# Single-tile output staging with all stores on the sync queue, the last tile woven into a spent input buffer, and a reworked semaphore teardown

A Trainium2 kernel in Tile, reviewed for correctness before it was run.

## The reference

~~~python
import numpy as np
def setup_inputs():
    batch, seq, dim = 32, 256, 1024
    return {
        "x": np.random.randn(batch, seq, dim).astype(np.float32),
        "y": np.random.randn(batch, seq, dim).astype(np.float32),
    }
def reference(x: np.ndarray, y: np.ndarray) -> np.ndarray:
    batch, seq, dim = x.shape
    result = np.zeros((batch, seq, dim * 2), dtype=np.float32)
    result[..., 0::2] = x
    result[..., 1::2] = y
    return result.astype(np.float32)
import numpy as _np_drawn
_drawn = setup_inputs
def setup_inputs():
    _np_drawn.random.seed(255864058)
    return _drawn()
~~~

## The kernel before

This version passed the check below.

~~~python
import concourse.bass as bass
import concourse.tile as tile
from concourse import mybir
def _interleave(nc, x, y, out):
    P = 128
    W = 8192
    H = W // 2
    total = 1
    for s in x.shape:
        total *= s
    n = total // (P * W)
    assert n * P * W == total
    def rows(ap, names, k):
        flat = ap.rearrange("b s d -> (b s d)")
        return flat[k * names : (k + 1) * names].rearrange("(p w) -> p w", p=P)
    fp32 = mybir.dt.float32
    xt = [nc.alloc_sbuf_tensor(f"xt{b}", [P, W], fp32).ap() for b in (0, 1)]
    yt = [nc.alloc_sbuf_tensor(f"yt{b}", [P, W], fp32).ap() for b in (0, 1)]
    ot = [nc.alloc_sbuf_tensor(f"ot{b}", [P, W], fp32).ap() for b in (0, 1)]
    xsem = [nc.alloc_semaphore(f"xsem{b}") for b in (0, 1)]
    hsem = nc.alloc_semaphore("hsem")
    ysem = [nc.alloc_semaphore(f"ysem{b}") for b in (0, 1)]
    woven = nc.alloc_semaphore("woven")
    osem = [nc.alloc_semaphore(f"osem{b}") for b in (0, 1)]
    xs = [rows(x, P * W, k) for k in range(n)]
    ys = [rows(y, P * W, k) for k in range(n)]
    os_ = [rows(out, 2 * P * W, k) for k in range(n)]
    nc.sync.dma_start(out=xt[0][:, :H], in_=xs[0][:, :H]).then_inc(xsem[0], 16)
    nc.scalar.dma_start(out=xt[0][:, H:], in_=xs[0][:, H:]).then_inc(hsem, 16)
    for k in range(n):
        b = k % 2
        if k >= 2:
            nc.sync.wait_ge(woven, 4 * (k - 2) + 3)
        if k:
            nc.sync.dma_start(out=xt[b], in_=xs[k]).then_inc(xsem[b], 16)
        if k >= 2:
            nc.sync.wait_ge(woven, 4 * (k - 2) + 4)
        nc.sync.dma_start(out=yt[b], in_=ys[k]).then_inc(ysem[b], 16)
    for k in range(n):
        b = k % 2
        for h in (0, 1):
            c = slice(h * H, (h + 1) * H)
            if h == 0:
                nc.vector.wait_ge(xsem[b], 16 * (k // 2 + 1))
            elif k == 0:
                nc.vector.wait_ge(hsem, 16)
            if k:
                nc.vector.wait_ge(osem[h], 16 * k)
            nc.vector.tensor_copy(out=ot[h][:, 0::2], in_=xt[b][:, c]).then_inc(woven, 1)
            if h == 0:
                nc.vector.wait_ge(ysem[b], 16 * (k // 2 + 1))
            nc.vector.tensor_copy(out=ot[h][:, 1::2], in_=yt[b][:, c]).then_inc(woven, 1)
    for k in range(n):
        for h in (0, 1):
            nc.scalar.wait_ge(woven, 4 * k + 2 * h + 2)
            nc.scalar.dma_start(
                out=os_[k][:, h * W : (h + 1) * W], in_=ot[h]
            ).then_inc(osem[h], 16)
    nc.scalar.wait_ge(osem[0], 16 * n)
    used = sorted(s.num for s in [*xsem, hsem, *ysem, woven, osem[0]])
    assert used == list(range(used[0], used[-1] + 1)), used
    nc.scalar.sem_clear(range(used[0], used[-1] + 1))
    nc.tensor.nop(nofuse=True).wait_op(osem[1], 16 * n, "sem-ge").then_inc(
        osem[1], -16 * n
    )
def kernel_body(tc, x, y, out):
    nc = tc.nc
    tc.close()
    tc.compile()
    _interleave(nc, x, y, out)
    blocks = nc.main_func.blocks
    for engine in (mybir.EngineType.SP, mybir.EngineType.Activation):
        opening = blocks[0].instructions
        at, moved = next(
            (b, i)
            for b in blocks[1:]
            for i in b.instructions
            if i.engine == engine and i.opcode == "DMACopy"
        )
        assert not (moved.sync_info and moved.sync_info.on_wait)
        body = at.instructions
        body.remove(moved)
        gate = next(
            n
            for n, i in enumerate(opening)
            if i.engine == engine and i.opcode == "Drain"
        )
        opening.insert(gate, moved)
        at.instructions = body
        blocks[0].instructions = opening
_INS = ['x', 'y']
_OUTS = [((32, 256, 2048), 'float32')]
def kernel(**inputs):
    import numpy as _np
    import concourse.bacc as _bacc
    import concourse.tile as _tile
    from concourse import mybir as _mybir
    from concourse.bass_utils import run_bass_kernel_spmd as _run
    nc = _bacc.Bacc("TRN2", target_bir_lowering=False, num_devices=1)
    arrays, args = {}, []
    for name in _INS:
        a = _np.ascontiguousarray(inputs[name])
        if a.dtype.kind in "iu":
            a = a.astype(_np.int64)
        arrays[f"in_{name}_dram"] = a
        args.append(nc.dram_tensor(f"in_{name}_dram", a.shape, _mybir.dt.from_np(a.dtype), kind="ExternalInput").ap())
    for i, (shape, dtype) in enumerate(_OUTS):
        dt = _mybir.dt.from_np(_np.dtype(dtype))
        args.append(nc.dram_tensor(f"out_{i}_dram", shape, dt, kind="ExternalOutput").ap())
    with _tile.TileContext(nc) as tc:
        kernel_body(tc, *args)
    r = _run(nc, [arrays], core_ids=[0])
    got = tuple(r.results[0][f"out_{i}_dram"] for i in range(len(_OUTS)))
    return got[0]
~~~

## The change

The rewrite places each x tile beside its y tile in one double-buffered `pair` and weaves both into one 64 KiB-per-partition `ot`, so each of the eight tiles leaves in a single store. Loads and stores share the sync queue. The last tile is woven into the input pair that is no longer needed, so it does not wait for the previous store. The scalar engine clears most semaphores while that final store is still in flight, and sync resets `last` when the store lands.

~~~diff
--- before.py
+++ after.py
@@ -13,57 +13,60 @@
     def rows(ap, names, k):
         flat = ap.rearrange("b s d -> (b s d)")
         return flat[k * names : (k + 1) * names].rearrange("(p w) -> p w", p=P)
     fp32 = mybir.dt.float32
-    xt = [nc.alloc_sbuf_tensor(f"xt{b}", [P, W], fp32).ap() for b in (0, 1)]
-    yt = [nc.alloc_sbuf_tensor(f"yt{b}", [P, W], fp32).ap() for b in (0, 1)]
-    ot = [nc.alloc_sbuf_tensor(f"ot{b}", [P, W], fp32).ap() for b in (0, 1)]
+    pair = [nc.alloc_sbuf_tensor(f"pair{b}", [P, 2 * W], fp32).ap() for b in (0, 1)]
+    xt = [p[:, :W] for p in pair]
+    yt = [p[:, W:] for p in pair]
+    ot = nc.alloc_sbuf_tensor("ot", [P, 2 * W], fp32).ap()
     xsem = [nc.alloc_semaphore(f"xsem{b}") for b in (0, 1)]
     hsem = nc.alloc_semaphore("hsem")
     ysem = [nc.alloc_semaphore(f"ysem{b}") for b in (0, 1)]
     woven = nc.alloc_semaphore("woven")
-    osem = [nc.alloc_semaphore(f"osem{b}") for b in (0, 1)]
+    osem = nc.alloc_semaphore("osem")
+    last = nc.alloc_semaphore("last")
     xs = [rows(x, P * W, k) for k in range(n)]
     ys = [rows(y, P * W, k) for k in range(n)]
     os_ = [rows(out, 2 * P * W, k) for k in range(n)]
     nc.sync.dma_start(out=xt[0][:, :H], in_=xs[0][:, :H]).then_inc(xsem[0], 16)
     nc.scalar.dma_start(out=xt[0][:, H:], in_=xs[0][:, H:]).then_inc(hsem, 16)
+    def load(k):
+        b = k % 2
+        if k:
+            nc.sync.dma_start(out=xt[b], in_=xs[k]).then_inc(xsem[b], 16)
+        nc.sync.dma_start(out=yt[b], in_=ys[k]).then_inc(ysem[b], 16)
+    load(0)
+    load(1)
+    for k in range(n):
+        nc.sync.wait_ge(woven, 4 * k + 4)
+        src = ot if k < n - 1 else pair[n % 2]
+        nc.sync.dma_start(out=os_[k], in_=src).then_inc(
+            osem if k < n - 1 else last, 16
+        )
+        if k + 2 < n:
+            load(k + 2)
     for k in range(n):
         b = k % 2
-        if k >= 2:
-            nc.sync.wait_ge(woven, 4 * (k - 2) + 3)
-        if k:
-            nc.sync.dma_start(out=xt[b], in_=xs[k]).then_inc(xsem[b], 16)
-        if k >= 2:
-            nc.sync.wait_ge(woven, 4 * (k - 2) + 4)
-        nc.sync.dma_start(out=yt[b], in_=ys[k]).then_inc(ysem[b], 16)
-    for k in range(n):
-        b = k % 2
-        for h in (0, 1):
-            c = slice(h * H, (h + 1) * H)
-            if h == 0:
-                nc.vector.wait_ge(xsem[b], 16 * (k // 2 + 1))
-            elif k == 0:
-                nc.vector.wait_ge(hsem, 16)
-            if k:
-                nc.vector.wait_ge(osem[h], 16 * k)
-            nc.vector.tensor_copy(out=ot[h][:, 0::2], in_=xt[b][:, c]).then_inc(woven, 1)
-            if h == 0:
+        dst = ot if k < n - 1 else pair[n % 2]
+        nc.vector.wait_ge(xsem[b], 16 * (k // 2 + 1))
+        if k == 0:
+            nc.vector.wait_ge(hsem, 16)
+        elif k < n - 1:
+            nc.vector.wait_ge(osem, 16 * k)
+        for first, half in ((0, xt[b]), (1, yt[b])):
+            if first:
                 nc.vector.wait_ge(ysem[b], 16 * (k // 2 + 1))
-            nc.vector.tensor_copy(out=ot[h][:, 1::2], in_=yt[b][:, c]).then_inc(woven, 1)
-    for k in range(n):
-        for h in (0, 1):
-            nc.scalar.wait_ge(woven, 4 * k + 2 * h + 2)
-            nc.scalar.dma_start(
-                out=os_[k][:, h * W : (h + 1) * W], in_=ot[h]
-            ).then_inc(osem[h], 16)
-    nc.scalar.wait_ge(osem[0], 16 * n)
-    used = sorted(s.num for s in [*xsem, hsem, *ysem, woven, osem[0]])
+            for h in (0, 1):
+                nc.vector.tensor_copy(
+                    out=dst[:, 2 * h * H + first : 2 * (h + 1) * H : 2],
+                    in_=half[:, h * H : (h + 1) * H],
+                ).then_inc(woven, 1)
+    nc.scalar.wait_ge(osem, 16 * (n - 1))
+    nc.scalar.wait_ge(woven, 4 * n)
+    used = sorted(s.num for s in [*xsem, hsem, *ysem, osem, woven])
     assert used == list(range(used[0], used[-1] + 1)), used
     nc.scalar.sem_clear(range(used[0], used[-1] + 1))
-    nc.tensor.nop(nofuse=True).wait_op(osem[1], 16 * n, "sem-ge").then_inc(
-        osem[1], -16 * n
-    )
+    nc.sync.nop(nofuse=True).wait_op(last, 16, "sem-ge").then_inc(last, -16)
 def kernel_body(tc, x, y, out):
     nc = tc.nc
     tc.close()
     tc.compile()
~~~

## The check

The check is the build for the chip, then a run in the instruction-level simulator with its race detector on. The run must end, and the outputs must be finite and agree with the reference within bounds. The ways it can end:

A. it passes
B. a data race: two accesses to the same memory (SBUF, PSUM or DRAM) that nothing orders, a PSUM bank conflict among them
C. a semaphore race: a wait that different increments can meet, or an increment or clear that is not ordered with a wait and can change what the wait sees
D. deadlock or hang: instructions wait on each other for ever, whether the build finds the cycle, the simulator stops, or the run times out
E. NaN or inf turns up in an output or on the way
F. wrong values: finite, but they differ from the reference by more than the check allows
G. a read of memory that was never written or still holds another tile's data, or an access out of bounds
H. the build refuses the kernel: no space, an operand or instruction that the hardware rules do not allow, or a check of the builder such as low-precision accumulation
I. the chip stops the program with an error

## The review, before the run

Sizes: `total` is 8388608 and `P * W` is 1048576, so n = 8. SBUF holds two `pair` tensors of 64 KiB per partition and `ot` of 64 KiB. That is 192 KiB, the same as before, so space is not a concern.

**Indices and values.** `dst[:, 2 * h * H + first : 2 * (h + 1) * H : 2]` gives 4096 columns for each of the four combinations of `h` and `first`. This matches `half[:, h * H : (h + 1) * H]`. The four writes are disjoint and fill all 16384 columns. x goes to even and y to odd positions, and the flat order agrees with the reference. fp32 copies are exact. Nothing is read unwritten: at k = 0 vector waits for both `xsem[0]` and `hsem`.

**Loads into `pair`.** `load(k + 2)` follows `nc.sync.wait_ge(woven, 4 * k + 4)`, so all four copies of tile k have finished reading. `xsem[b]` and `ysem[b]` rise by 16 per load to 64. Vector waits for `16 * (k // 2 + 1)`, with one load in flight per semaphore. Safe.

**`ot`.** Store k waits for `woven` at 4k+4. Vector at k = 1..6 waits for `osem` at 16k, so all earlier stores have landed. Seven stores bring `osem` to 112, which is `16 * (n - 1)`. Safe.

**Last tile.** k = 7 reads `pair[1]` and writes `pair[n % 2]`, which is `pair[0]`. Loads into `pair[0]` ended with tile 6, and vector waited for those. The remaining hazard is write after read on vector. Tile 6's copies read `xt[0]` and `yt[0]`, and tile 7's copies overwrite them with no semaphore between. The `xsem[1]` wait only carries `woven` 24 transitively, so it does not cover tile 6.

Vector is a strict in-order queue, and the hazard that the Trainium skill's page "VectorE: DVE Perf Modes" measures there is read after write, not this direction. Another copy also stands between each last reader and the first overwriter. It is probably accepted, but it is a second suspect.

**Teardown: the place that deserves the least trust.** Scalar runs `nc.scalar.wait_ge(osem, 16 * (n - 1))`, then `nc.scalar.wait_ge(woven, 4 * n)`, then `sem_clear` over a range that includes `woven`. Every wait on a cleared semaphore must come before that clear:

- Vector's waits on `xsem`, `hsem`, `ysem` and `osem` all precede its last increment of `woven`, which scalar waits for. Ordered.
- Sync's waits on `woven` up to 28 precede store 6, whose `osem` increment scalar waits for. Ordered.
- Sync's wait at k = 7 is `woven >= 32`. Scalar's own last wait is also `woven >= 32`. After its wait, sync only issues the last store, which increments `last`, and the closing nop, which waits for `last` and lowers it, and scalar never waits for `last`.

So one increment, the 32nd, releases both engines, and nothing makes scalar's clear follow sync's wait. If scalar gets there first, `woven` becomes 0, sync never sees 32, the last store is never issued and sync hangs. With usual timing sync is already parked at the wait and both are released together, so values would probably be right. A detector that checks clears against waits should still report it.

The old version had no such gap. Its sync waits stopped at `woven` 24, and the later `woven` waits belonged to scalar itself, which precede its clear in program order. Moving the stores to sync moved the final `woven` wait to another engine and left the clear behind.

**Other checks.** `last` is allocated after `osem`, so the contiguity assert holds, and `last` is outside the cleared range. Its wait and its decrement by 16 sit on one sync instruction. The block surgery still finds the two opening DMAs, neither with a wait. A store row is exactly 64 KiB per partition, and the element count of 16384 divides easily. Strided copies have SBUF operands at equal start partitions.

Chances: A 20%, B 16%, C 56%, D 4%, E 0.5%, F 1%, G 1%, H 1%, I 0.5%.

Forecast: C.

## The result

The version failed with a data race.

~~~text
RaceCondition: Single-core race (core 0)
WRITE(pair0) without proper synchronization with prior op READ(pair0) which is DVE instruction #25, but this WRITE is only synchronized with DVE instructions through #24.
Prior Instruction I-160 : DVE TensorCopy wait:S[osem]>=96 out=[dt.float32@ot_set:[[16384, 128], [2, 4096]]] in=[dt.float32@pair0_set:[[16384, 128], [1, 4096]]]  update:S[woven]++1
Current Instruction I-166 : DVE TensorCopy wait:S[xsem1]>=64 out=[dt.float32@pair0_set:[[16384, 128], [2, 4096]]] in=[dt.float32@pair1_set:[[16384, 128], [1, 4096]]]  update:S[woven]++1
~~~

## The repair

A later version passed the same check. Against the failing version:

~~~diff
--- before.py
+++ after.py
@@ -52,6 +52,8 @@
             nc.vector.wait_ge(hsem, 16)
         elif k < n - 1:
             nc.vector.wait_ge(osem, 16 * k)
+        else:
+            nc.vector.wait_ge(woven, 4 * k)
         for first, half in ((0, xt[b]), (1, yt[b])):
             if first:
                 nc.vector.wait_ge(ysem[b], 16 * (k // 2 + 1))
@@ -60,11 +62,10 @@
                     out=dst[:, 2 * h * H + first : 2 * (h + 1) * H : 2],
                     in_=half[:, h * H : (h + 1) * H],
                 ).then_inc(woven, 1)
-    nc.scalar.wait_ge(osem, 16 * (n - 1))
-    nc.scalar.wait_ge(woven, 4 * n)
+    nc.sync.wait_ge(osem, 16 * (n - 1))
     used = sorted(s.num for s in [*xsem, hsem, *ysem, osem, woven])
     assert used == list(range(used[0], used[-1] + 1)), used
-    nc.scalar.sem_clear(range(used[0], used[-1] + 1))
+    nc.sync.sem_clear(range(used[0], used[-1] + 1))
     nc.sync.nop(nofuse=True).wait_op(last, 16, "sem-ge").then_inc(last, -16)
 def kernel_body(tc, x, y, out):
     nc = tc.nc
~~~

## Which parts matter

Each of these was run through the same check:

- only the part of the repair at lines 55 to 55 (from `for first, half in ((0, xt[b]), (1, yt[b])):`) of the failing version: failed with a semaphore race ("SemaphoreRace: Activation (I-174) clears semaphore 105:woven from 32 to 0 and is not ordered after SP (I-115)'s wait for it >= 32, which this update can make false again: on hardware the wait may pass before that, after it, or never.")
- only the part of the repair at lines 63 to 67 (from `nc.scalar.wait_ge(osem, 16 * (n - 1))`) of the failing version: failed with a data race, as before

## Why

The fault is in the last trip of the vector loop. With n = 8, trip k = 7 sets `dst = ot if k < n - 1 else pair[n % 2]`, which is `pair[0]`, the buffer that trip 6 has just been reading. No semaphore orders trip 7's writes after those reads.

Each trip makes four copies, so trip 6 makes DVE copies 25 to 28 and trip 7 makes 29 to 32. The prior instruction I-160 waits for `S[osem]>=96`. That is `16 * k` at k = 6, on the first copy of the trip, which is number 25. It reads `pair0` columns 0 to 4095. The current instruction I-166 waits for `S[xsem1]>=64`, which is trip 7's first copy, number 29. It writes the even columns 0 to 8190 of `pair0`, so the two overlap.

The "through #24" is as far as that wait reaches. `xsem[1]` reaches 64 with the x load of tile 7. Sync issues `load(k + 2)` for tile 7 in its trip k = 5, after `nc.sync.wait_ge(woven, 4 * k + 4)`, which is 24. Tile 7's data therefore proves that copies 1 to 24 are finished, and nothing about 25 to 28. The `ysem[1]` wait later in the trip comes from the same `load` call and reaches no further.

Trips 1 to 6 had the edge for free. `nc.vector.wait_ge(osem, 16 * k)` needs store k - 1, which sync issues after `woven` reaches 4k, so all copies of the previous trip are finished. The last trip skips that wait under `elif k < n - 1`, because it does not write `ot`. The order against the previous trip's reads went with it.

The repair line that removes the data race is the added branch `nc.vector.wait_ge(woven, 4 * k)`. At k = 7 it waits for 28. Only vector's copies increment `woven`, so the wait passes only after copies 25 to 28 have completed. This is a real ordering edge before copy 29 and cures the race. It also covers the overlaps that the message does not list, such as copy 28 reading `yt[0]` and copy 30 writing even columns 8192 to 16382.

The move of the final wait and `sem_clear` from scalar to sync has nothing to do with this message: run alone, it failed with the same data race. It cures a second fault. With only the added vector wait, the run failed with a SemaphoreRace between Activation's clear of `woven` and SP's wait for 32. On sync, the clear follows that wait in program order. Both parts are needed to pass.

The failing version reports the data race first, which fits the code: scalar cannot clear before `woven` is 32, and so not before copy 29 has completed. The runs do not settle what the missing edge would do to the values.

## On a chip

For the second fault, the SemaphoreRace message says that on hardware SP's wait may pass before the clear, after it, or never. For the data race, nothing shown settles harm on a chip. The Trainium skill's page "VectorE: DVE Perf Modes" measures stale reads for an unsynchronised read after write on this engine and gives no such measurement for a later instruction's write after an earlier one's read. By the code, at least one other copy stands between each reader and the writer that overlaps it, so visible damage looks unlikely but is unproven.

## The review in hindsight

The review found the exact place and the exact number: it wrote that the `xsem[1]` wait "only carries `woven` 24 transitively, so it does not cover tile 6". It then set this aside with "It is probably accepted, but it is a second suspect" and chose C.

The assumption there was that program order on one in-order engine counts as order for the detector. Its support was that vector is a strict in-order queue, that the skill's measurement concerns read after write, and that another copy stands between each last reader and the first overwriter. None of these is a semaphore edge, and a hazard left unmeasured in one direction is not one shown to be safe. No line of the code closed the suspicion.

The code also settles which fault comes first if both are real. The clear waits for `woven` at 32, so copy 29 must have completed before it. An unordered write in copy 29 precedes the clear in every run.

The semaphore race that it forecast is real. The run with only the added vector wait reports it, between the clear and the wait that the review named. It was the second fault to surface.

## What to carry to other kernels

When the last trip of a loop drops a wait because its output goes to another buffer, work out what else that wait was ordering; here the `osem` wait also proved that the previous trip's reads were finished. When a spent input buffer becomes an output, count its last readers and find a wait that covers them, on the same engine too, since this race detector does not take program order on the vector engine as enough. After finding one fault, keep looking: the clear on another engine was a second one, hidden until the first was removed.
